# A change to a kernel

A Trainium2 kernel in Tile. Each change is traced through the code before it is run; then its result is given, and at the end why.

## The inputs

From the reference program:

~~~python
D_MODEL = 1024
BATCH = 1
SEQ = 1024
DEPTH = 1
N_HEADS = 8
QK_NOPE_DIM = 64
QK_ROPE_DIM = 32
V_HEAD_DIM = 64
Q_LORA_RANK = 384
KV_LORA_RANK = 256
ROPE_BASE = 10000.0
Q_BLOCK = 128
QK_DIM = QK_NOPE_DIM + QK_ROPE_DIM
ATTN_WIDTH = N_HEADS * V_HEAD_DIM
CONV_CHANNELS = 512
CONV_KERNEL = 31
N_GROUPS = 4
EXPERTS_PER_GROUP = 8
TOP_K_IN_GROUP = 2
D_EXPERT = 128
EPS = 1e-6
SPLIT_POINTS = tuple(int(v) for v in np.cumsum([Q_LORA_RANK, KV_LORA_RANK, QK_ROPE_DIM, 2 * CONV_CHANNELS]))
IN_COLS = Q_LORA_RANK + KV_LORA_RANK + QK_ROPE_DIM + 2 * CONV_CHANNELS + 2 * D_MODEL
kernel_name = "hybrid_mla_conformer_hmoe_adaln"
_drawn_inputs = setup_inputs
def setup_inputs(seed: int = 0) -> dict:
    key = jax.random.key(seed)
    ks = iter(jax.random.split(key, 32))
    L, D = DEPTH, D_MODEL
    def nrm(shape, scale):
        return jax.random.normal(next(ks), shape, jnp.float32) * scale
    x = nrm((BATCH, SEQ, D), 1.0)
    c = nrm((BATCH, D), 1.0)
    offsets = jax.random.randint(next(ks), (BATCH, 1), 0, 1024, dtype=jnp.int32)
    positions = offsets + jnp.arange(SEQ, dtype=jnp.int32)[None, :]
    G, E, F = N_GROUPS, EXPERTS_PER_GROUP, D_EXPERT
    return {
        "x": x, "c": c, "positions": positions,
        "ada_w": nrm((L, D, 6 * D), 0.5 * D ** -0.5),
        "ada_b": nrm((L, 6 * D), 0.02),
        "norm1_g": 1.0 + nrm((L, D), 0.02),
        "norm2_g": 1.0 + nrm((L, D), 0.02),
        "w_in": nrm((L, D, IN_COLS), D ** -0.5),
        "q_norm_g": 1.0 + nrm((L, Q_LORA_RANK), 0.02),
        "w_uq": nrm((L, Q_LORA_RANK, N_HEADS * QK_DIM), Q_LORA_RANK ** -0.5),
        "kv_norm_g": 1.0 + nrm((L, KV_LORA_RANK), 0.02),
        "w_ukv": nrm((L, KV_LORA_RANK, N_HEADS * (QK_NOPE_DIM + V_HEAD_DIM)), KV_LORA_RANK ** -0.5),
        "w_o_attn": nrm((L, ATTN_WIDTH, D), ATTN_WIDTH ** -0.5),
        "conv_w": nrm((L, CONV_KERNEL, CONV_CHANNELS), CONV_KERNEL ** -0.5),
        "conv_b": nrm((L, CONV_CHANNELS), 0.02),
        "conv_ln_g": 1.0 + nrm((L, CONV_CHANNELS), 0.02),
        "conv_ln_b": nrm((L, CONV_CHANNELS), 0.02),
        "w_conv_out": nrm((L, CONV_CHANNELS, D), CONV_CHANNELS ** -0.5),
        "w_out": nrm((L, D, D), D ** -0.5),
        "router_group_w": nrm((L, D, G), D ** -0.5),
        "router_group_b": nrm((L, G), 0.01),
        "router_expert_w": nrm((L, D, G * E), D ** -0.5),
        "router_expert_b": nrm((L, G * E), 0.01),
        "expert_w_gate": nrm((L, G, E, D, F), D ** -0.5),
        "expert_w_up": nrm((L, G, E, D, F), D ** -0.5),
        "expert_w_down": nrm((L, G, E, F, D), F ** -0.5),
        "final_norm_g": 1.0 + nrm((D,), 0.02),
    }
def setup_inputs(seed=0):
    import zlib
    import numpy as np
    out = dict(_drawn_inputs(seed))
    spreads = {}
    factors = {'ada_b': 3.121,
     'norm1_g': 8.0,
     'norm2_g': 5.187,
     'q_norm_g': 8.0,
     'w_uq': 2.967,
     'kv_norm_g': 8.0,
     'conv_b': 8.0,
     'conv_ln_g': 8.0,
     'conv_ln_b': 8.0,
     'router_group_b': 8.0,
     'router_expert_b': 8.0,
     'final_norm_g': 2.799}
    for name, (base, spread) in spreads.items():
        noise = np.random.default_rng([zlib.crc32(name.encode()), seed]).standard_normal(out[name].shape)
        drawn = base * np.exp(spread * noise) if base else spread * noise
        out[name] = __import__('jax').numpy.asarray(drawn.astype(out[name].dtype))
    for name, factor in factors.items():
        out[name] = (out[name] * factor).astype(out[name].dtype)
    return out
~~~

## The kernel

This version passes the check below. Parts that the changes do not touch are left out, as marked.

~~~python
import math
from contextlib import ExitStack
from fractions import Fraction
import numpy as np
import concourse.bass as bass
import concourse.tile as tile
from concourse import mybir
from concourse.bass import ds
from concourse.masks import make_identity
from concourse._compat import with_exitstack
F32 = mybir.dt.float32
F32R = mybir.dt.float32r
# ... lines 13 to 16 left out
OP = mybir.AluOpType
# ... lines 18 to 20 left out
P = 128
T = 1024
D = 1024
NT = T // P
KD = D // P
H = 8
DN = 64
DR = 32
DQ = DN + DR
DV = 64
QL = 384
KL = 256
# ... lines 33 to 40 left out
SCALE = DQ ** -0.5
# ... lines 42 to 44 left out
def hybrid_layer(ctx: ExitStack, tc: tile.TileContext, x, c, positions, ada_w, ada_b, norm1_g,
# ... lines 46 to 50 left out
    V, A, G, PE, SY = nc.vector, nc.scalar, nc.gpsimd, nc.tensor, nc.sync
# ... lines 52 to 57 left out
    def open_pool(name, side=None, space=None, bufs=1):
        kw = dict(name=name, bufs=bufs, reuse_waits="tile")
        if side:
            kw["side"] = side
        if space is not None:
            kw["space"] = space
        st = ExitStack()
        return st.enter_context(tc.tile_pool(**kw)), st
    consts, _s = open_pool("consts", "left")
# ... lines 67 to 70 left out
    def bank(name, tag, bufs):
        return psum.tile([P, 512], F32, name=name, tag=tag, bufs=bufs)
# ... lines 73 to 84 left out
    def f32(ap):
        return ap.bitcast(F32)
    def mm3(ps, lh, ll, rh, rl, first, last):
        PE.matmul(ps, lh, rh, start=first, stop=False)
        PE.matmul(ps, lh, rl, start=False, stop=False)
        PE.matmul(ps, ll, rh, start=False, stop=last)
# ... lines 91 to 94 left out
        V.tensor_single_scalar(di, h.bitcast(I32), 1, op=OP.arith_shift_right)
# ... lines 96 to 118 left out
    ident = consts.tile([P, P], F32, name="ident")
# ... lines 120 to 122 left out
    G.iota(iota_i, pattern=[[1, P]], base=0, channel_multiplier=0)
# ... lines 124 to 126 left out
    G.iota(pidx_i, pattern=[[0, 1]], base=0, channel_multiplier=1)
# ... lines 128 to 130 left out
    V.tensor_scalar(tri, iota_f, pidx, None, op0=OP.is_gt)
# ... lines 132 to 152 left out
    def column_vectors():
        pt = ps_tr("pcols")
        PE.transpose(pt[:, :NR], rows[:NR, :], ident[:NR, :NR])
        V.tensor_copy(cols, pt[:, :NR])
    def conv_columns():
        pt = ps_tr("pcw")
# ... lines 159 to 184 left out
        def nearest(dst, src, unit, scale=None):
# ... lines 186 to 210 left out
        V.tensor_tensor(tt, tt, r, op=OP.subtract)
# ... lines 212 to 221 left out
        A.activation(cs_t, c_sb, AF.Tanh, scale=0.5)
        V.scalar_tensor_tensor(cact, cs_t, 1.0, c_sb, op0=OP.add, op1=OP.mult)
# ... lines 224 to 229 left out
        V.tensor_single_scalar(tmp, src, 16, op=OP.arith_shift_right)
        V.tensor_copy(hi, tmp)
        V.tensor_single_scalar(tmp, src, 65535, op=OP.bitwise_and)
# ... lines 233 to 236 left out
        V.tensor_scalar(dst, tmp, 0.0, NEG, op0=OP.is_gt, op1=OP.mult)
# ... lines 238 to 243 left out
        pr = pro.tile([1, 2, NT], F32, name="pos_r")
# ... lines 245 to 259 left out
    hT = [[hpool.tile([P, KD, 512], F32R, name=f"hT{n}{s}") for s in "hl"] for n in range(2)]
# ... lines 261 to 276 left out
    def x_square(t):
        n, i = divmod(t, 4)
        A.activation(hT[n][1][:, 2 * i:2 * i + 2].rearrange("p a b -> p (a b)"), xts[t], AF.Square,
                     accum_out=ms[:, t:t + 1])
# ... lines 281 to 320 left out
    def ada_steps(j, k0, k1):
        acc = ada_accs(j)[0]
        for k in range(k0, k1):
            w, c1 = adaw_[j][k // 4][:, k % 4], cact[:, k:k + 1]
# ... lines 325 to 329 left out
    def ada_pool(j):
        acc = ada_accs(j)[1]
        for k in range(KS, KD):
            w, c1 = adaw_[j][k // 4][:, k % 4], cact[:, k:k + 1]
            to = acc if k == KS else w
            if k in AK:
                A.activation(to, w, AF.Copy, scale=c1)
            else:
                G.tensor_scalar(to, w, c1, 0.0, op0=OP.mult, op1=OP.add)
            if k > KS:
                G.tensor_tensor(acc, acc, w, op=OP.add)
    def ada_products(j):
        yield from ada_steps(j, 0, KS)
        V.tensor_tensor(ada_acc[j][0], ada_acc[j][0], ada_acc[j][1], op=OP.add)
    ada_ps = {}
    def ada_sum(j):
        ada_ps[j] = ps_o(f"pf{j}")
        for b in range(2):
            PE.matmul(ada_ps[j][:, b:b + 1], ada_acc[j][0][:, b], ones_c, start=True, stop=True)
# ... lines 349 to 359 left out
    def ada_block(b):
        acc = sb.tile([P, D], F32, name=f"acc{b}", tag="acc", bufs=1)
        for k in range(KD):
            w = sb.tile([P, D], F32, name=f"aw{b}{k}", tag="aw", bufs=4)
            SY.dma_start(w, adaw[:, k, b])
            if k == 0:
                V.tensor_scalar_mul(acc, w, cact[:, 0:1])
            else:
                V.scalar_tensor_tensor(acc, w, cact[:, k:k + 1], acc, op0=OP.mult, op1=OP.add)
        p = ps_o(f"pa{b}")
        for j in range(KD):
            PE.matmul(p[:, j:j + 1], acc[:, j * P:(j + 1) * P], ones_c, start=True, stop=True)
        V.tensor_tensor(ada[:, 8 * b:8 * b + 8], p[:, :KD],
                        cols[:, R_AB + 8 * b:R_AB + 8 * b + 8], op=OP.add)
    def lo_part(lo, full, hi):
        G.tensor_tensor(lo, full, f32(hi), op=OP.subtract)
    def h_lo(n, k):
        lo_part(hT[n][1][:, k], xn[n, k], hT[n][0][:, k])
    def w_split(w, hi, lo):
        A.copy(hi, w)
# ... lines 380 to 399 left out
    UW = T + CK - 1
    u, cacc = [], []
    for j in range(4):
        ut = cvp.tile([P, UW], F32, name=f"u{j}", tag="cu", bufs=4)
        G.memset(ut[:, :CK - 1], 0.0)
        u.append(ut)
    def glu(j, n, pa, pb):
        th = sa.tile([P, 512], F32, name=f"th{j}{n}", tag="th", bufs=2)
        A.activation(th, pb, AF.Tanh, scale=0.5)
# ... lines 409 to 413 left out
    order_s.enter_context(tc.manual_schedule(engines={mybir.EngineType.SP}))
    order_t = ExitStack()
    order_t.enter_context(tc.manual_schedule())
# ... lines 417 to 446 left out
    def second_half(k):
        p = x_trans(1, k)
        A.activation(xn[1, k], p, AF.Identity, scale=s1[:, k:k + 1], bias=ada[:, k:k + 1])
        A.copy(hT[1][0][:, k], xn[1, k])
# ... lines 451 to 454 left out
    for k in range(1, KD + 1):
# ... lines 456 to 466 left out
        if k == 4:
            streams.append(x_norm(4, 8))
# ... lines 469 to 471 left out
        A.copy(hT[0][0][:, k - 1], xn[0, k - 1])
# ... lines 473 to 497 left out
    def conv_taps(j, k0, k1):
        if k0 == 0:
            cacc.append(cvp.tile([P, UW], F32, name=f"cacc{j}", tag="ca", bufs=4))
        a = cacc[j][:, :T]
        for k in range(k0, k1):
            if k == 0:
                V.tensor_scalar(a, u[j][:, :T], cw[:, j, 0:1], cols[:, R_CB + j:R_CB + j + 1],
                                op0=OP.mult, op1=OP.add)
            else:
                V.scalar_tensor_tensor(a, u[j][:, k:k + T], cw[:, j, k:k + 1], a,
# ... lines 508 to 511 left out
    NL = QL + KL + DR
    sl, sl_s = open_pool("sl", "right")
    wl = []
    for k in range(KD):
        w = sa.tile([P, NL], F32, name=f"wl{k}", tag="raw", bufs=3)
        SY.dma_start(w, w_in2[k * P:(k + 1) * P, :NL])
        hi = sl.tile([P, NL], F32R, name=f"wlh{k}")
        lo = sl.tile([P, NL], F32R, name=f"wll{k}")
        A.copy(hi, w)
        G.tensor_tensor(lo, w, f32(hi), op=OP.subtract)
        wl.append((hi, lo))
    for t in range(NT):
        n, i = divmod(t, 4)
        z = sa.tile([P, NL], F32, name=f"z{t}", tag="th", bufs=2)
        for c0, c1 in ((0, QL), (QL, NL)):
            p = ps_mm(f"pz{t}{c0}")
            for k in range(KD):
                hh, hl = (hT[n][s][:, k, i * P:(i + 1) * P] for s in range(2))
                mm3(p[:, :c1 - c0], hh, hl, wl[k][0][:, c0:c1], wl[k][1][:, c0:c1], k == 0, k == KD - 1)
            A.copy(z[:, c0:c1], p[:, :c1 - c0])
        A.dma_start(lscr[t * P:(t + 1) * P, :], z)
    sl_s.close()
    sb, sb_s = open_pool("sb2", "right")
    s2row = consts.tile([P, 32], F32, name="s2row")
    def ada_rest():
# ... lines 537 to 541 left out
        PE.transpose(p[:32, :P], s2row, ident)
# ... lines 543 to 545 left out
    bst = consts.tile([P, NT, 6], F32, name="bst")
    mv = consts.tile([P, NT, 2], F32, name="mv")
    vv = consts.tile([P, NT], F32, name="vv")
    cs = []
    def conv_stats():
        tokn = [sb.tile([P, CC], F32, name=f"tokn{t}", tag="xn", bufs=8) for t in range(NT)]
        for t in range(NT):
            p = ps_tr(f"cT{t}")
            for j in range(4):
                PE.transpose(p[:, j * P:(j + 1) * P], cacc[j][:, t * P:(t + 1) * P], ident)
            V.bn_stats(bst[:, t], p)
            V.bn_aggr(mv[:, t], bst[:, t])
            A.copy(tokn[t], p)
        V.tensor_copy(vv, mv[:, :, 1])
        rsqrt(rstd, vv, 1.0, EPS)
        for t in range(NT):
            V.tensor_scalar(tokn[t], tokn[t], mv[:, t, 0:1], rstd[:, t:t + 1],
                            op0=OP.subtract, op1=OP.mult)
        for j in range(4):
            ch = cvp.tile([P, T], F32R, name=f"csh{j}", tag="cu", bufs=4)
            cl = cvp.tile([P, T], F32R, name=f"csl{j}", tag="ca", bufs=4)
            cs.append((ch, cl))
        return tokn
    def conv_act(n, tokn):
        for j in range(4):
            ch, cl = cs[j]
            p = ps_tr(f"cB{j}{n}")
            for i in range(4):
                PE.transpose(p[:, i * P:(i + 1) * P], tokn[4 * n + i][:, j * P:(j + 1) * P], ident)
# ... lines 575 to 578 left out
            A.activation(th, xg, AF.Tanh, scale=0.5)
            V.scalar_tensor_tensor(xg, th, 1.0, xg, op0=OP.add, op1=OP.mult)
            sl = slice(n * 512, (n + 1) * 512)
            A.activation(ch[:, sl], xg, AF.Copy, scale=0.5)
            V.scalar_tensor_tensor(cl[:, sl], xg, 0.5, f32(ch[:, sl]), op0=OP.mult, op1=OP.subtract)
    for m in range(16):
        w = w_cols(f"wg{m}", C0 + 2 * CC + m * P)
        for n in range(2):
            p = proj(w, n, f"pg{m}{n}")
            gt = sa.tile([P, 512], F32, name=f"gt{m}{n}", tag="gt", bufs=2)
            A.activation(gt, p, AF.Tanh, scale=0.5)
# ... lines 590 to 599 left out
    sc, sc_s = open_pool("sc", "right")
    lnp, lnp_s = open_pool("lnp", "right")
    sa_s.close()
    hpool_s.close()
    sp, sp_s = open_pool("sp", "left")
    ctx.enter_context(sp_s)
    slot_of = {}
    def slot(name, i, shape, dt=F32):
        pool, n_ = slot_of[i]
        return pool.tile(shape, dt, name=name, tag=n_, bufs=1)
    def add_slots(letter, pool, n_):
        for i in range(n_):
            slot_of[f"{letter}{i}"] = (pool, f"{letter}{i}")
    add_slots("S", sp, 18)
    lp, lp_s = open_pool("lp", "left")
    latT = [[lp.tile([P, 5, 512], F32R, name=f"lat{n}{s}") for s in "hl"] for n in range(2)]
    def rope(eng, dst, src, cosb, sinb, tmp):
# ... lines 617 to 620 left out
        eng.tensor_tensor(dst[:, :NF], a[:, 0], b[:, 1], op=OP.subtract)
        eng.tensor_tensor(dst[:, NF:], a[:, 1], b[:, 0], op=OP.add)
    def lat_small(tg, pool):
        return [pool.tile([P, NT, w], F32, name=f"{tg}{nm}") for nm, w in (("kpe", DR), ("lss", 2), ("lrs", 2))]
    def load_lat(tg, pool, small, alloc, bank_, latT, halves):
        kpe, lss, lrs = small
        for n in halves:
            ln = []
            for i in range(4):
                t = 4 * n + i
                w = alloc(f"{tg}ln{t}")
                SY.dma_start(w, lscr[t * P:(t + 1) * P, :])
                for s, (c0, c1) in enumerate(((0, QL), (QL, QL + KL))):
                    A.activation(latT[n][0][:, i, :c1 - c0], w[:, c0:c1], AF.Square,
                                 scale=(1.0, (QL / KL) ** 0.5)[s], accum_out=lss[:, t, s:s + 1])
                ln.append(w)
            t4 = slice(4 * n, 4 * n + 4)
            rsqrt(lrs[:, t4].rearrange("p t s -> p (t s)"), lss[:, t4].rearrange("p t s -> p (t s)"),
                  1.0 / QL, EPS)
            for i in range(4):
                t = 4 * n + i
                w = ln[i]
                rt = pool.tile([P, 2, 2, NF], F32, name=f"{tg}rt{t}", tag="rt", bufs=2)
                rope(G, kpe[:, t], w[:, QL + KL:], cosT[:, t], sinT[:, t], rt)
                A.activation(w[:, :QL], w[:, :QL], AF.Copy, scale=lrs[:, t, 0:1])
                V.tensor_scalar_mul(w[:, QL:QL + KL], w[:, QL:QL + KL], lrs[:, t, 1:2])
            for cc in range(5):
                p = bank_(f"{tg}lT{n}{cc}")
                for i in range(4):
                    PE.transpose(p[:, i * P:(i + 1) * P], ln[i][:, cc * P:(cc + 1) * P], ident)
                A.copy(latT[n][0][:, cc], p)
                V.tensor_tensor(latT[n][1][:, cc], p, f32(latT[n][0][:, cc]), op=OP.subtract)
    def conv_out(m):
# ... lines 654 to 657 left out
        A.copy(wh, w)
        G.tensor_tensor(wlo, w, f32(wh), op=OP.subtract)
# ... lines 660 to 667 left out
            SY.dma_start(mscr[m][:, sl_], g)
    lsm = lat_small("m", lp)
    kpe = lsm[0]
    for n in range(2):
        conv_out(n)
        load_lat("m", lp, lsm, lambda nm: lnp.tile([P, NL], F32, name=nm, tag="ln", bufs=4), ps_tr, latT, (n,))
    gneg = consts.tile([P, 3], F32, name="gneg")
    V.tensor_scalar_mul(gneg, cols[:, R_QG:R_QG + 3], -1.0)
    wq = []
    for k in range(3):
        w = lnp.tile([P, H // 2, 2, DQ], F32, name=f"wuq{k}", tag="raw", bufs=1)
        SY.dma_start(w.rearrange("p a b d -> p (a b d)"), w_uq[0][k * P:(k + 1) * P, :])
        hi = slot(f"wqh{k}", f"S{10 + 2 * k}", [P, H, P], F32R)
        lo = slot(f"wql{k}", f"S{11 + 2 * k}", [P, H, P], F32R)
        tmp = lnp.tile([P, H // 2, 2, P], F32, name=f"wqt{k}", tag="wt", bufs=1)
        g, gm = cols[:, R_QG + k:R_QG + k + 1], gneg[:, k:k + 1]
        HF = DR // 2
        for par in range(2):
            o_n, o_p = (0, DN) if par == 0 else (DN, 0)
            src_, dst_ = w[:, :, par], tmp[:, :, par]
            A.activation(dst_[:, :, o_n:o_n + DN], src_[:, :, :DN], AF.Copy, scale=g)
            A.activation(dst_[:, :, o_p:o_p + DR], src_[:, :, DN:], AF.Copy, scale=g)
            V.tensor_scalar_mul(dst_[:, :, o_p + DR:o_p + DR + HF], src_[:, :, DN + HF:], gm)
            V.tensor_scalar_mul(dst_[:, :, o_p + DR + HF:o_p + 2 * DR], src_[:, :, DN:DN + HF], g)
        flat = tmp.rearrange("p a b d -> p (a b) d")
        A.copy(hi, flat)
        G.tensor_tensor(lo, flat, f32(hi), op=OP.subtract)
        wq.append((hi, lo))
        conv_out(2 + k)
    wk = [slot(f"wk{s}", f"S{16 + i}", [P, 2, H, DN], F32R) for i, s in enumerate("hl")]
    wv = [slot(f"wv{s}", f"S{6 + i}", [P, 2, H, DV], F32R) for i, s in enumerate("hl")]
    for k in range(2):
        w = lnp.tile([P, H, DN + DV], F32, name=f"wukv{k}", tag="wt", bufs=1)
        SY.dma_start(w.rearrange("p h e -> p (h e)"), w_ukv[0][k * P:(k + 1) * P, :])
        g = cols[:, R_KG + k:R_KG + k + 1]
        for (hi, lo), o in ((wk, 0), (wv, DN)):
            A.activation(hi[:, k], w[:, :, o:o + DN], AF.Copy, scale=g)
            V.scalar_tensor_tensor(lo[:, k], w[:, :, o:o + DN], g, f32(hi[:, k]), op0=OP.mult, op1=OP.subtract)
    tabs = [slot(f"tab{s}", f"S{4 + i}", [P, T]) for i, s in enumerate("eo")]
    for n in range(2):
        tok3 = lnp.tile([P, 4, 3 * DN], F32, name=f"tok3{n}", tag="raw", bufs=1)
        V.memset(tok3, 1.0)
        for i, tb in enumerate((cosT, cosT, sinT, sinT)):
            V.tensor_copy(tok3[:, :, DN + i * NF:DN + (i + 1) * NF], tb[:, 4 * n:4 * n + 4])
        for par in range(2):
            p = ps_tr(f"tb{par}{n}")
            for i in range(4):
                PE.transpose(p[:, i * P:(i + 1) * P], tok3[:, i, par * DN:par * DN + P], ident)
            A.copy(tabs[par][:, n * 512:(n + 1) * 512], p)
    for m in range(5, KD):
        conv_out(m)
    lnp_s.close()
# ... lines 720 to 725 stand in the diff
    HB = 512
    zer = aw.tile([P, HB], BF16, name="zer")
    V.memset(zer, 0.0)
    def pe_rows(par):
        return slice(DN, P) if par == 0 else slice(0, DN)
    def fill_kpe(tg, kpe, tmp, tiles):
        V.tensor_copy(tmp.rearrange("p t (r d) -> p t r d", d=DR),
                      kpe[:, :, None, :].to_broadcast([P, NT, P // DR, DR]))
        for n in range(2):
            p = bank(f"{tg}kp{n}", "up", 2)
            for i in range(4):
                PE.transpose(p[:, i * P:(i + 1) * P], tmp[:, 4 * n + i], ident)
            for par, hi, lo in tiles[n]:
                r = pe_rows(par)
                A.copy(hi[r], p[r])
                V.tensor_tensor(lo[r], p[r], f32(hi[r]), op=OP.subtract)
    def proj_keys(tg, pr, n, latT, pair):
        p = bank(f"{tg}uk{pr}{n}", "up", 2)
        for k in range(2):
            w = [wk[s][:, k, 2 * pr:2 * pr + 2].rearrange("p h e -> p (h e)") for s in range(2)]
            mm3(p, w[0], w[1], latT[n][0][:, 3 + k], latT[n][1][:, 3 + k], k == 0, k == 1)
        for par in range(2):
            r = slice(par * DN, (par + 1) * DN)
            hi, lo = pair[par]
            A.copy(hi[r], p[r])
            V.tensor_tensor(lo[r], p[r], f32(hi[r]), op=OP.subtract)
    def proj_query(tg, h, n, latT, q, v):
        p = bank(f"{tg}uq{h}{n}", "up", 2)
        for k in range(3):
            mm3(p, wq[k][0][:, h], wq[k][1][:, h], latT[n][0][:, k], latT[n][1][:, k], k == 0, k == 2)
# ... lines 756 to 764 stand in the diff
            w = min(HB, L - c0)
            p = bank(f"{nm}S{c0}", "S", 3)
            kh, kl = kT[c0 // HB]
            mm3(p[:, :w], q[0][:, qs], q[1][:, qs], kh[:, :w], kl[:, :w], True, True)
            for a0, a1, mk in mask(c0, c0 + w):
                V.tensor_tensor_reduce(s[:, a0:a1], p[:, a0 - c0:a1 - c0], mk, scale=1.0, scalar=-3.0e38,
                                       op0=OP.add, op1=OP.max, accum_out=m[:, nm_:nm_ + 1])
                nm_ += 1
# ... lines 773 to 779 stand in the diff
            p = bank(f"{nm}pp{b0}", "pp", 2)
            for b in range(b0, b1):
                PE.transpose(p[:, (b - b0) * P:(b - b0 + 1) * P], s[:, b * P:(b + 1) * P], ident)
            A.copy(pT[:, b0 * P:b1 * P], p[:, :(b1 - b0) * P])
    def values(pr, i, nb, pTs, po):
        for b in range(nb):
# ... lines 786 to 817 stand in the diff
        next_query(par, 0)
    Vp = [slot(f"V{i}", f"S{i}", [P, 2, H, DV]) for i in range(4)]
    Vt = [Vp[t // 2][:, t % 2] for t in range(NT)]
    for t in range(NT):
        n, i = divmod(t, 4)
        p = bank(f"uv{t}", "S", 3)
        for k in range(2):
            lh, ll = (latT[n][s][:, 3 + k, i * P:(i + 1) * P] for s in range(2))
            mm3(p, lh, ll, wv[0][:, k].rearrange("p h e -> p (h e)"), wv[1][:, k].rearrange("p h e -> p (h e)"),
                k == 0, k == 1)
# ... lines 828 to 834 stand in the diff
    for pr in range(H // 2):
        for n in range(2):
            u0 = 16 * pr + 8 * n
            if n == 0:
                jobs = [(0, lambda pr=pr: next_query(2 * pr, 1)), (2, lambda pr=pr: proj_keys("m", pr, 1, latT, kb1)),
                        (4, lambda pr=pr: next_query(2 * pr + 1, 1))]
            elif pr + 1 < H // 2:
                jobs = [(0, lambda pr=pr + 1: next_query(2 * pr, 0)),
                        (2, lambda pr=pr + 1: proj_keys("m", pr, 0, latT, kb0[pr % 2])),
                        (4, lambda pr=pr + 1: next_query(2 * pr + 1, 0))]
            else:
                jobs = []
            for d, f in jobs:
# ... lines 848 to 864 stand in the diff
            if 0 <= v < NU:
                transposed(f"u{v}", units[v][2] + 1, *st[v])
            v = u - AV
# ... lines 868 to 882 stand in the diff
    ctx.enter_context(wp_s)
    add_slots("W", wp, 9)
    wov_ = []
    for k in range(4):
        w = slot(f"wp{k}", "W8", [P, D])
        SY.dma_start(w, w_o_attn[0][k * P:(k + 1) * P, :])
        hi = slot(f"wph{k}", f"W{2 * k}", [P, D], F32R)
        lo = slot(f"wpl{k}", f"W{2 * k + 1}", [P, D], F32R)
        A.copy(hi, w)
        G.tensor_tensor(lo, w, f32(hi), op=OP.subtract)
        wov_.append((hi, lo))
    vreg = nc.values_load(vflag[0:1, 0:1], min_val=0, max_val=1)
    with tc.If(vreg > 0):
        fb, fb_s = open_pool("fb", "right")
        def fbig(name, tag, bufs=1, dt=F32):
            return fb.tile([P, T], dt, name="f" + name, tag=tag, bufs=bufs)
        flat_ = [[fb.tile([P, 5, 512], F32R, name=f"flat{n}{s}") for s in "hl"] for n in range(2)]
# ... lines 900 to 906 stand in the diff
        fk = [[fb.tile([P, 2, 512], F32R, name=f"fk{n}{par}", tag="k", bufs=4) for par in range(2)] for n in range(2)]
        fk = [[[w[:, s] for s in range(2)] for w in fk[n]] for n in range(2)]
        fill_kpe("f", fsm[0], fbig("kp4", "s").rearrange("p (t c) -> p t c", c=P),
                 [[(par, *fk[n][par]) for par in range(2)] for n in range(2)])
        for pr in range(H // 2):
            for n in range(2):
                proj_keys("f", pr, n, flat_, fk[n])
            for n in range(2):
# ... lines 915 to 923 stand in the diff
                    pTs = []
                    for par in range(2):
# ... lines 926 to 938 stand in the diff
    xp, xp_s = open_pool("xp", "right")
# ... lines 940 to 954 stand in the diff
        SY.dma_start(t_, bass.AP(tensor=a.tensor, offset=a.offset, ap=[[0, P], [1, D]]))
        return t_
    NR_ = 8 + E
    GP = 8
    rw = xp.tile([P, KD, NR_], F32, name="rw")
    rws = xp.tile([P, KD, NR_], F32, name="rws")
    G.memset(rw, 0.0)
    with nc.allow_non_contiguous_dma(reason="router weights have narrow rows"):
        SY.dma_start(rw[:, :, :NG], router_group_w[0].rearrange("(k p) g -> p k g", p=P))
        SY.dma_start(rw[:, :, GP:], router_expert_w[0].rearrange("(k p) g -> p k g", p=P))
    rb = xp.tile([P, NR_], F32, name="rb")
    V.memset(rb, -3.0e38)
    for ap, a0, n_ in ((router_group_b, 0, NG), (router_expert_b, GP, E)):
        SY.dma_start(rb[:, a0:a0 + n_], bass.AP(tensor=ap.tensor, offset=ap.offset, ap=[[0, P], [1, n_]]))
    V.tensor_tensor(rws, rw, s2row[:, 16:24][:, :, None].to_broadcast([P, KD, NR_]), op=OP.mult)
    shm = slot("shm", "S4", [P, KD, P])
    pcr = bank("pcr", "lg", 1)
    for k in range(KD):
        A.copy(shm[:, k], s2row[:, 8 + k:9 + k].to_broadcast([P, P]))
        PE.matmul(pcr[:, :NR_], shm[:, k], rw[:, k], start=(k == 0), stop=(k == KD - 1))
    V.tensor_tensor(rb, rb, pcr[:, :NR_], op=OP.add)
    gt1b = bc_row("gt1b", "S3", 0)
    wov = []
    def split_wout(k, s_hi, s_lo):
        raw = slot(f"wor{k}", f"S{4 + k % 2}", [P, D])
        SY.dma_start(raw, w_out[0][k * P:(k + 1) * P, :])
        (V if k % 2 else G).tensor_tensor(raw, raw, gt1b, op=OP.mult)
        hi, lo = slot(f"woh{k}", s_hi, [P, D], F32R), slot(f"wol{k}", s_lo, [P, D], F32R)
        A.copy(hi, raw)
        V.tensor_tensor(lo, raw, f32(hi), op=OP.subtract)
        wov.append((hi, lo))
    yT = {}
    for n in range(2):
        for m in range(KD):
            yt = slot(f"y{m}{n}", f"R{8 + m}" if n == 0 else f"S{10 + m}", [P, 2, 512], F32R)
            hi, lo = yT[m, n] = (yt[:, 0], yt[:, 1])
            sl_ = slice(n * 512, (n + 1) * 512)
            gm_ = slot(f"gm{m}{n}", f"S{(8 * n + m) % 3}", [P, 2, 512])
            g = gm_[:, 0]
            SY.dma_start(g, gscr[m][:, sl_])
            SY.dma_start(gm_[:, 1], mscr[m][:, sl_])
            p = bank(f"pm{m}{n}", "mm", 4)
            for k in range(4):
                mm3(p, wov_[k][0][:, m * P:(m + 1) * P], wov_[k][1][:, m * P:(m + 1) * P],
                    aT[k, n][0], aT[k, n][1], k == 0, k == 3)
            V.scalar_tensor_tensor(g, g, 1.0, p, op0=OP.add, op1=OP.mult)
            G.tensor_tensor(g, g, gm_[:, 1], op=OP.add)
            A.activation(hi, g, AF.Copy, scale=0.5)
            V.scalar_tensor_tensor(lo, g, 0.5, f32(hi), op0=OP.mult, op1=OP.subtract)
            if n == 0 and m % 2:
                k = m // 2
                split_wout(k, *((("R16", "R17"), ("R18", "R19"), ("S6", "S7"), ("S8", "S9"))[k]))
        for k in (4, 5) if n == 0 else (6, 7):
            split_wout(k, f"R{2 * k - 8}", f"R{2 * k - 7}")
# ... lines 1009 to 1017 left out
    for t in range(NT):
        for s in range(2):
            G.tensor_scalar(vals[:, t, s, 0:1], pidx, float(t * P + 1), None, op0=OP.add)
    tab = bank("tab", "tab", 1)
    def sm(name, shape, dt=F32):
        return xp.tile([P] + shape, dt, name=name, tag=name, bufs=2)
    cns, route_end = {}, [None, None]
    def route(t, p, rst):
        lg = sm("lg", [NR_])
        V.scalar_tensor_tensor(lg, p, rst, rb, op0=OP.mult, op1=OP.add)
        g8, gi, e8, ei = sm("g8", [8]), sm("gi", [8], U32), sm("e8", [8]), sm("ei", [8], U32)
        V.max(g8, lg[:, :GP])
        V.max_index(gi, g8, lg[:, :GP])
        goh = sm("goh", [NG])
        V.tensor_scalar(goh, iota_f[:, :NG], gi[:, 0:1], None, op0=OP.is_equal)
        pr = sm("pr", [NG, NE])
        V.tensor_tensor(pr, lg[:, GP:].rearrange("p (g e) -> p g e", e=NE),
                        goh[:, :, None].to_broadcast([P, NG, NE]), op=OP.mult)
        es = sm("es", [NE])
# ... lines 1037 to 1039 left out
        oh = sm("oh", [2, NE])
        for s in range(2):
            V.tensor_scalar(oh[:, s], iota_f[:, :NE], ei[:, s:s + 1], None, op0=OP.is_equal)
        V.tensor_tensor(ohs[:, t].rearrange("p s (g e) -> p s g e", e=NE),
                        goh[:, None, :, None].to_broadcast([P, 2, NG, NE]),
                        oh[:, :, None, :].to_broadcast([P, 2, NG, NE]), op=OP.mult)
        cn = sm("cn", [E], BF16)
        V.tensor_tensor(cn, ohs[:, t, 0], ohs[:, t, 1], op=OP.add)
        cns[t] = cn
        sc_ = sm("sc", [4])
        ngm, zg, p2 = (sc_[:, i:i + 1] for i in range(3))
        w1, w2 = vals[:, t, 0, 1:2], vals[:, t, 1, 1:2]
        eg4 = sm("eg4", [NG])
        V.tensor_scalar_mul(ngm, g8[:, 0:1], -1.0)
        A.activation(eg4, lg[:, :NG], AF.Exp, bias=ngm, accum_out=zg)
        route_end[0] = A.activation(p2, e8[:, 0:1], AF.Exp, scale=-1.0, bias=e8[:, 1:2]).ins
        V.scalar_tensor_tensor(w1, p2, 1.0, zg, op0=OP.add, op1=OP.mult)
        V.reciprocal(w1, w1)
        V.tensor_tensor(w2, p2, w1, op=OP.mult)
    def ranks_of(t):
        prk = bank(f"rk{t}", "lg", 1)
        PE.matmul(prk[:, :E], tri, cns[t], start=True, stop=False)
        PE.matmul(prk[:, :E], ones_b, cum, start=False, stop=True)
        V.tensor_tensor(cum, cum, cns[t], op=OP.add)
        for s in range(2):
            jk = sm(f"jk{s}", [E])
            V.scalar_tensor_tensor(jk, ohs[:, t, s], 1.0, prk[:, :E], op0=OP.mult, op1=OP.mult,
                                   accum_out=ranks[:, t, s:s + 1])
    def table_step(pt_, t, iot):
        am = sm("am", [2, P])
        V.tensor_tensor(am, iot[:, None, :].to_broadcast([P, 2, P]),
                        ranks[:, t, :, None].to_broadcast([P, 2, P]), op=OP.is_equal)
        bv = sm("bv", [2, 3, E])
        V.tensor_tensor(bv, ohs[:, t, :, None, :].to_broadcast([P, 2, 3, E]),
                        vals[:, t, :, :, None].to_broadcast([P, 2, 3, E]), op=OP.mult)
        for s in range(2):
            PE.matmul(pt_, am[:, s], bv[:, s].rearrange("p a e -> p (a e)"), start=(t == 0 and s == 0),
                      stop=(t == NT - 1 and s == 1))
    seq = ([f"W{i}" for i in (4, 5, 6, 7, 8, 3, 1, 2)] + [f"R{i}" for i in range(8, 16)]
# ... lines 1079 to 1081 left out
    for j in range(NS, 3 * E):
        seq.append(seq[min((j - NS) * (3 * E - LEAD - 1) // (3 * E - NS - 1), j - LAG)])
    raws = {}
    def load_expert(nm, places, wg_ap, wu_ap, wd_ap, after=()):
        r = [slot(f"r{q}{nm}", places[j], [P, D]) for j, q in enumerate("gud")]
        for j, a in enumerate(after):
# ... lines 1088 to 1093 left out
    def load_e(e, after=None):
# ... lines 1095 to 1105 left out
    def x1_load(t):
        x1s[t] = slot(f"x1_{t}", f"S{(t + 1) % 3}", [P, D])
        x1_in.append(SY.dma_start(x1s[t], x2[t * P:(t + 1) * P, :]).ins)
# ... lines 1109 to 1115 left out
    def trans_half(t, n):
        sl_ = slice(n * 512, (n + 1) * 512)
        if n == 0:
            x1T[t] = slot(f"x1T{t}", ("S5", "W0")[t % 2], [P, D])
        p = bank(f"x1p{t}{n}", "tr", 2)
        for i in range(4):
            k = 4 * n + i
            PE.transpose(p[:, i * P:(i + 1) * P], x1s[t][:, k * P:(k + 1) * P], ident)
        A.copy(x1T[t][:, sl_], p)
        junk = slot(f"junk{t}{n}", "S4", [P, 512])
        A.activation(junk, x1s[t][:, sl_], AF.Square, accum_out=ms2[:, t, n:n + 1])
    def scale_tile(t):
        V.tensor_tensor(ms2[:, t, 0:1], ms2[:, t, 0:1], ms2[:, t, 1:2], op=OP.add)
        c1 = slice(t, t + 1)
        rsqrt(rst2[:, c1], ms2[:, t, 0:1], 1.0 / D, EPS)
        for s in range(2):
            A.copy(vals[:, t, s, 2:3], rst2[:, c1])
    def logits_half(t, n):
        if n == 0:
            lgs[t] = bank(f"lgp{t}", *(("lg", 1) if t < NT - 1 else ("mm", 4)))
        for k in range(4 * n, 4 * n + 4):
            PE.matmul(lgs[t][:, :NR_], x1T[t][:, k * P:(k + 1) * P], rws[:, k], start=(k == 0), stop=(k == KD - 1))
    order = [(t, n, k) for t in range(NT - 2) for n in range(2) for k in range(KD)]
    KH, KM = 2, 4
    MAN = {mybir.EngineType.PE}
# ... lines 1141 to 1145 left out
    for rel, n, f in ((0, 0, lambda t: add_half(t, 0)), (2, 0, lambda t: trans_half(t, 0)),
# ... lines 1147 to 1151 left out
        for t in range(NT):
            events.setdefault(order.index((t, n, KD - 1)) + 1 + rel, []).append((f, t))
# ... lines 1154 to 1156 left out
    with tc.manual_schedule(engines=MAN):
        for i in range(max(events) + 1):
# ... lines 1159 to 1163 left out
            if i < len(order):
                t, n, k = order[i]
                if (t, n) not in pss:
                    pss[t, n] = bank(f"po{t}{n}", "mm", 4)
# ... lines 1168 to 1182 left out
    pc = bank("pcnt", "lg", 1)
    PE.matmul(pc[:, :E], ones_b, cum, start=True, stop=True)
# ... lines 1185 to 1190 left out
    V.tensor_single_scalar(nbk, nbk, 7, op=OP.arith_shift_right)
    psum_s.close()
    psum, psum_s = open_pool("psum4", space=PSUM)
    xgs = [slot(f"xg{i}", f"S{i}", [P, D]) for i in (0, 4, 1, 2)]
    NX = len(xgs)
    gathers = []
    for w in xgs[:NX - 1]:
        G.memset(w, 0.0)
    cnt = [0]
    hids = [consts.tile([P, P], F32, name=f"hid{i}", tag=t) for i, t in enumerate(("cosT", "sinT"))]
    hdr = slot("hdr", "S16", [P, 2, 2, P], F32R)
    def expert(nm, xb, raw, src, wcol, rcol, keep=None):
        i_ = cnt[0]
        cnt[0] += 1
        if i_ == NX - 1:
            with tc.issue_after(gathers[-1]):
                G.memset(xb, 0.0)
        g_ = G.indirect_dma_start(out=xb, out_offset=None, in_=xscr,
                             in_offset=bass.IndirectOffsetOnAxis(ap=src, axis=0),
                             bounds_check=T - 1, oob_is_err=False)
        gathers.append(g_.ins)
        yield
        rg, ru, rd = raw()
        rdh, rdl = (slot(f"rd{s}{nm}", f"R{2 + 2 * (i_ % 2) + j}", [P, D], F32R) for j, s in enumerate("hl"))
        if i_ < 2:
            with tc.issue_after(route_end[0]):
                A.copy(rdh, rd)
            with tc.issue_after(route_end[1]):
                V.tensor_tensor(rdl, rd, f32(rdh), op=OP.subtract)
        else:
            A.copy(rdh, rd)
            V.tensor_tensor(rdl, rd, f32(rdh), op=OP.subtract)
        A.activation(xb, xb, AF.Copy, scale=rcol)
        xT = slot(f"xT{nm}", ("S5", "W0")[i_ % 2], [P, D])
        xv = xb.rearrange("t (p k) -> t k p", k=KD)
        for q in range(2):
            p = bank(f"xp{nm}{q}", "tr", 2)
            for i in range(4):
                k = 4 * q + i
                c, ks = slice(i * P, (i + 1) * P), slice(k * P, (k + 1) * P)
                PE.transpose(p[:, c], xv[:, k, :], ident)
            for i in range(4):
# ... lines 1233 to 1237 left out
                else:
                    A.activation(xT[:, ks], p[:, c], AF.Identity, scale=h2c[:, 0, k:k + 1], bias=h2c[:, 1, k:k + 1])
        yield
        pa = bank(f"pe{nm}", "pe", 2)
        for o, w in ((0, rg), (P, ru)):
            for k in range(KD):
                ks = slice(k * P, (k + 1) * P)
                PE.matmul(pa[:, o:o + P], w[:, ks], xT[:, ks], start=(k == 0), stop=(k == KD - 1))
        hid = hids[i_ % 2]
        hdh, hdl = (hdr[:, i_ % 2, j] for j in range(2))
        A.activation(hid, pa[:, :P], AF.Tanh, scale=0.5)
        V.scalar_tensor_tensor(hid, hid, 1.0, pa[:, :P], op0=OP.add, op1=OP.mult)
        V.tensor_tensor(hid, hid, pa[:, P:2 * P], op=OP.mult)
        A.copy(hdh, hid)
        V.tensor_tensor(hdl, hid, f32(hdh), op=OP.subtract)
        yield
        ob = slot(f"ob{nm}", ("R6", "R7", "S17")[i_ % 3], [P, D])
        for n in range(2):
            sl_ = slice(n * 512, (n + 1) * 512)
            p = bank(f"pd{nm}{n}", "pd", 4)
            mm3(p, hdh, hdl, rdh[:, sl_], rdl[:, sl_], True, True)
            V.scalar_tensor_tensor(ob[:, sl_], p, wcol, gt2b[:, sl_], op0=OP.mult, op1=OP.mult)
            if keep:
                kept_last[0] = A.copy(keep[0][:, sl_], ob[:, sl_]).ins
                V.tensor_tensor(keep[1][:, sl_], ob[:, sl_], f32(keep[0][:, sl_]), op=OP.subtract)
        if keep:
            return
        G.indirect_dma_start(out=yscr, out_offset=bass.IndirectOffsetOnAxis(ap=src, axis=0),
                             in_=ob, in_offset=None, bounds_check=T - 1, oob_is_err=False,
                             compute_op=OP.add)
    last = {}
    for j, w in enumerate(seq[:3 * E]):
# ... lines 1270 to 1274 left out
    def keep_slots(e):
        kept[e] = [slot(f"{nm}{e}", next(free), [P, D], F32R) for nm in ("kh", "kl", "km")]
        at = xp.tile([P, NT], F32, name=f"at{e}", tag="at", bufs=1)
        V.tensor_scalar(at, iota_f[:, :NT], -float(P), srcf[:, e:e + 1], op0=OP.mult, op1=OP.add)
        V.tensor_tensor(kept[e][2].rearrange("p (t q) -> p t q", q=P), iota_f[:, None, :].to_broadcast([P, NT, P]),
                        at[:, :, None].to_broadcast([P, NT, P]), op=OP.is_equal)
# ... lines 1281 to 1295 left out
    gfin = slot("gfin", next(free), [P, D])
# ... lines 1297 to 1299 left out
    r0 = [slot(*a, [P, D]) for a in r0]
    r1 = [slot(f"r1{t}", next(free), [P, D]) for t in range(NT)]
# ... lines 1302 to 1308 left out
    def sum_square(t):
        c = slice(t, t + 1)
        A.activation(r1[t], r0[t], AF.Square, accum_out=ms3[:, c])
        A.activation(rt3[:, c], ms3[:, c], AF.Sqrt, scale=1.0 / D, bias=eps_c)
    def scale_steps(t):
        c = slice(t, t + 1)
        V.tensor_scalar(ms3[:, c], ms3[:, c], -0.5 / D, -0.5 * EPS, op0=OP.mult, op1=OP.add)
        V.reciprocal(rst3[:, c], rt3[:, c])
        V.scalar_tensor_tensor(rt3[:, c], rst3[:, c], ms3[:, c], rst3[:, c], op0=OP.mult, op1=OP.mult)
        V.scalar_tensor_tensor(rst3[:, c], rt3[:, c], 1.5, rst3[:, c], op0=OP.add, op1=OP.mult)
    def pre(t):
        if t in SPLIT:
            G.tensor_tensor(r1[t], r0[t], gfin, op=OP.mult)
    def finish(t):
        if t in SPLIT:
            A.activation(r1[t], r1[t], AF.Copy, scale=rst3[:, t:t + 1])
# ... lines 1325 to 1330 left out
    with tc.manual_schedule(engines={mybir.EngineType.PE}):
        for t in range(NT + 1):
            if t < NT:
                for n in range(2):
                    p = bank(f"pk{t}{n}", "pd", 4)
# ... lines 1336 to 1356 left out
        V.tensor_scalar(iot, iot, float(P), None, op0=OP.add)
# ... lines 1358 to 1371 left out
        V.tensor_scalar(top, top, 0.0, None, op0=OP.is_gt)
        V.tensor_reduce(n_x, top, axis=AX.X, op=OP.add)
# ... lines 1374 to 1401 left out
def kernel(**inputs):
# ... lines 1403 to 1409 left out
    for name in _INS:
        a = _np.ascontiguousarray(inputs[name])
        arrays[f"in_{name}_dram"] = a
        args.append(nc.dram_tensor(f"in_{name}_dram", a.shape, _mybir.dt.from_np(a.dtype), kind="ExternalInput").ap())
    for i, (shape, dtype) in enumerate(_OUTS):
        dt = _mybir.dt.from_np(_np.dtype(dtype))
        args.append(nc.dram_tensor(f"out_{i}_dram", shape, dt, kind="ExternalOutput").ap())
# ... lines 1417 to 1421 left out
~~~

## The check

Each version is built for the chip and then run in the instruction-level simulator with its race detector on. The run must end, and the outputs must be finite and agree with the reference within bounds. A version can fail by a data race, a semaphore race, a deadlock, NaN or inf, wrong values, a read of memory that it has not written, or a refusal by the build. The simulator fills memory that was never written with NaN and refuses most reads of bytes that still belong to an earlier tile. Tile gives a tile its slot at its first write; tiles of one tag take their slots in the order in which the code first writes them, while other ready work may be reordered; a deadlock over slots is found when the kernel is built.

## Change 1, to the kernel above

~~~diff
--- before.py
+++ after.py
@@ -720,6 +720,10 @@
     sc_s.close()
     cvp_s.close()
     pro_s.close()
+    rp0, rp0_s = open_pool("rp0", "right")
+    ctx.enter_context(rp0_s)
+    for i in range(4):
+        slot_of[f"R{i}"] = (rp0, f"R{i}")
     aw, aw_s = open_pool("aw", "right")
     psum_s.close()
     psum, psum_s = open_pool("psum2", space=PSUM)
@@ -756,9 +760,9 @@
         V.tensor_tensor(v, p, tabs[h % 2][:, n * 512:(n + 1) * 512], op=OP.mult)
         A.copy(q[0], v)
         G.tensor_tensor(q[1], v, f32(q[0]), op=OP.subtract)
-    def softmax(nm, i, q, kT, nb, s, mask, rsum):
+    def softmax(nm, i, q, kT, nb, s, mask):
         L = nb * P
-        m = consts.tile([P, 4], F32, name=f"{nm}m", tag="mx", bufs=4)
+        m = consts.tile([P, 5], F32, name=f"{nm}m", tag="mx", bufs=5)
         qs = slice(i % 4 * P, (i % 4 + 1) * P)
         nm_ = 0
         for c0 in range(0, L, HB):
@@ -773,7 +777,10 @@
         if nm_ == 3:
             V.tensor_tensor(m[:, 1:2], m[:, 1:2], m[:, 2:3], op=OP.max)
         V.tensor_scalar(m[:, 3:4], m[:, 0:1], m[:, min(nm_, 2) - 1:min(nm_, 2)], -SCALE, op0=OP.max, op1=OP.mult)
-        A.activation(s[:, :L], s[:, :L], AF.Exp, scale=SCALE, bias=m[:, 3:4], accum_out=rsum)
+        rs = m[:, 4:5]
+        A.activation(s[:, :L], s[:, :L], AF.Exp, scale=SCALE, bias=m[:, 3:4], accum_out=rs)
+        V.reciprocal(rs, rs)
+        G.tensor_scalar(s[:, :L], s[:, :L], rs, 0.0, op0=OP.mult, op1=OP.add)
     def transposed(nm, nb, s, pT):
         for b0 in range(0, nb, 4):
             b1 = min(nb, b0 + 4)
@@ -786,32 +793,35 @@
             for par in range(2):
                 PE.matmul(po[par * DV:(par + 1) * DV, i % 4 * P:(i % 4 + 1) * P], Vt[b][:, 2 * pr + par],
                           pTs[par][:, b * P:(b + 1) * P], start=(b == 0), stop=(b == nb - 1))
-    def head_sums(tg, pr, n):
-        return consts.tile([P, 4, 2], F32, name=f"{tg}rs{pr}{n}", tag="rs", bufs=2)
-    def take(pr, n, po, rs, rb):
+    def take(pr, n, po):
         A.copy(attT[pr][:, n * 512:(n + 1) * 512], po)
-        V.reciprocal(rs, rs)
-        G.tensor_copy(rb.rearrange("p i (h d) -> p i h d", d=DV), rs[:, :, :, None].to_broadcast([P, 4, 2, DV]))
-    def divide(tg, pr, n, rb):
-        p = bank(f"{tg}rT{pr}{n}", "up", 2)
-        for i in range(4):
-            PE.transpose(p[:, i * P:(i + 1) * P], rb[:, i], ident)
-        a = attT[pr][:, n * 512:(n + 1) * 512]
-        V.tensor_tensor(a, a, p, op=OP.mult)
+    def split_att(cc, n):
+        at = aT[cc, n]
+        src_ = attT[cc][:, n * 512:(n + 1) * 512]
+        A.copy(at[0], src_)
+        V.tensor_tensor(at[1], src_, f32(at[0]), op=OP.subtract)
     def causal(i):
         def mask(c0, c1):
             d0 = i * P
             r = [(c0, min(c1, d0), zer[:, :min(c1, d0) - c0])] if d0 > c0 else []
             return r + ([(d0, c1, mdiag[:, i])] if c1 > d0 else [])
         return mask
-    kb0 = [[[aw.tile([P, 512], F32R, name=f"kb{b}{par}{s}") for s in "hl"] for par in range(2)] for b in range(2)]
+    kb0 = [[], []]
+    for par in range(2):
+        w = slot(f"kb0{par}", f"R{par}", [P, 2, 512], F32R)
+        kb0[0].append([w[:, s] for s in range(2)])
+        kb0[1].append([aw.tile([P, 512], F32R, name=f"kb1{par}{s}") for s in "hl"])
     kb1 = [[aw.tile([P, 512], F32R, name=f"kc{par}{s}") for s in "hl"] for par in range(2)]
     kp4 = slot("kp4", "S8", [P, NT, P])
     fill_kpe("m", kpe, kp4, [[(par, *kb0[b][par]) for b in range(2) for par in range(2)],
                              [(par, *kb1[par]) for par in range(2)]])
     qb = {}
     def next_query(h, n):
-        qb[h, n] = [aw.tile([P, 512], F32R, name=f"q{s}{h}{n}", tag=f"q{s}{n}", bufs=2) for s in "hl"]
+        if n:
+            qb[h, n] = [aw.tile([P, 512], F32R, name=f"q{s}{h}", tag=f"q{s}", bufs=2) for s in "hl"]
+        else:
+            w = slot(f"q0{h}", f"R{2 + h % 2}", [P, 2, 512], F32R)
+            qb[h, n] = [w[:, s] for s in range(2)]
         proj_query("m", h, n, latT, qb[h, n], aw.tile([P, 512], F32, name=f"qv{h}{n}", tag="qv", bufs=2))
     proj_keys("m", 0, 0, latT, kb0[0])
     for par in range(2):
@@ -828,7 +838,7 @@
         A.copy(Vt[t].rearrange("p h e -> p (h e)"), p)
     attT = [slot(f"att{i}", f"S{6 + i}", [P, T]) for i in range(4)]
     ORDER = ((3, 0, 2, 1), (7, 4, 6, 5))
-    AT, AV, AD = 3, 5, 8
+    AT, AV = 4, 6
     units = [(pr, n, i, par) for pr in range(H // 2) for n in range(2) for i in ORDER[n] for par in range(2)]
     NU = len(units)
     side = {}
@@ -848,17 +858,20 @@
                 side.setdefault(u0 + d, []).append(f)
     st = {}
     acc = {}
+    aT = {}
+    def early_split():
+        for cc in range(4):
+            at = slot(f"at{cc}0", f"R{cc}", [P, 2, 512], F32R)
+            aT[cc, 0] = (at[:, 0], at[:, 1])
+            split_att(cc, 0)
     with tc.manual_schedule(engines={mybir.EngineType.PE}):
-        for u in range(NU + AD + 1):
+        for u in range(NU + AV):
             if u < NU:
                 pr, n, i, par = units[u]
-                if u % 8 == 0:
-                    acc[pr, n] = [None, head_sums("m", pr, n)]
-                st[u] = (aw.tile([P, T], F32, name=f"s{u}", tag="sm", bufs=4),
+                st[u] = (aw.tile([P, T], F32, name=f"s{u}", tag="sm", bufs=5),
                          aw.tile([P, T], F32, name=f"pT{u}", tag="pt", bufs=4))
                 kT = [kb0[pr % 2][par], kb1[par]]
-                softmax(f"u{u}", i, qb[2 * pr + par, n], kT, i + 1, st[u][0], causal(i),
-                        acc[pr, n][1][:, i % 4, par:par + 1])
+                softmax(f"u{u}", i, qb[2 * pr + par, n], kT, i + 1, st[u][0], causal(i))
                 for f in side.get(u, ()):
                     f()
             v = u - AT
@@ -868,15 +881,12 @@
             if 0 <= v < NU and v % 2:
                 pr, n, i, _ = units[v]
                 if v % 8 == 1:
-                    acc[pr, n][0] = bank(f"mo{pr}{n}", "o", 1)
-                values(pr, i, i + 1, [st[v - 1][1], st[v][1]], acc[pr, n][0])
+                    acc[pr, n] = bank(f"mo{pr}{n}", "o", 1)
+                values(pr, i, i + 1, [st[v - 1][1], st[v][1]], acc[pr, n])
                 if v % 8 == 7:
-                    acc[pr, n].append(aw.tile([P, 4, P], F32, name=f"rb{pr}{n}", tag="rb", bufs=1))
-                    take(pr, n, *acc[pr, n])
-            v = u - AD
-            if 0 <= v < NU and v % 8 == 7:
-                pr, n = units[v][:2]
-                divide("m", pr, n, acc[pr, n][2])
+                    take(pr, n, acc[pr, n])
+                    if (pr, n) == (H // 2 - 1, 0):
+                        early_split()
     aw_s.close()
     lp_s.close()
     wp, wp_s = open_pool("wp", "left")
@@ -900,7 +910,7 @@
         fsm = lat_small("f", fb)
         load_lat("f", fb, fsm, lambda nm: fb.tile([P, NL], F32, name=nm, tag="k", bufs=4),
                  lambda nm: bank(nm, "up", 2), flat_, range(2))
-        pbh, pbl = fbig("bh", "bh"), fbig("bl", "bl")
+        pbh, pbl = (slot(f"fb{s}", f"R{i}", [P, T]) for i, s in enumerate("hl"))
         pbi, pbt = fbig("bi", "s", 1, I32), fbig("bt", "pt", 2, I32)
         SY.dma_start(pbi, pos_row)
         int_halves(pbh, pbl, pbi, pbt)
@@ -915,9 +925,10 @@
                 fq = []
                 for par in range(2):
                     h = 2 * pr + par
-                    fq.append([fb.tile([P, 512], F32R, name=f"fq{s}{h}{n}", tag="q" + s, bufs=2) for s in "hl"])
-                    proj_query("f", h, n, flat_, fq[par], fb.tile([P, 512], F32, name=f"fv{h}{n}", tag="rb", bufs=1))
-                po, rs = bank(f"fo{pr}{n}", "o", 1), head_sums("f", pr, n)
+                    w = slot(f"fq{h}{n}", f"R{2 + par}", [P, 2, 512], F32R)
+                    fq.append([w[:, s] for s in range(2)])
+                    proj_query("f", h, n, flat_, fq[par], fb.tile([P, 512], F32, name=f"fv{h}{n}", tag="qv", bufs=1))
+                po = bank(f"fo{pr}{n}", "o", 1)
                 for i in range(4 * n, 4 * n + 4):
                     mk = fbig(f"mk{pr}{i}", "mk")
                     later_than(mk, pbh, pbl, i, mk)
@@ -926,13 +937,13 @@
                         nm = f"f{pr}{i}{par}"
                         s = fbig("s" + nm, "s")
                         softmax(nm, i, fq[par], [fk[c][par] for c in range(2)], NT, s,
-                                lambda c0, c1: [(c0, c1, mk[:, c0:c1])], rs[:, i % 4, par:par + 1])
+                                lambda c0, c1: [(c0, c1, mk[:, c0:c1])])
                         pTs.append(fbig("pT" + nm, "pt", 2))
                         transposed(nm, NT, s, pTs[par])
                     values(pr, i, NT, pTs, po)
-                rb = fb.tile([P, 4, P], F32, name=f"frb{pr}{n}", tag="rb", bufs=1)
-                take(pr, n, po, rs, rb)
-                divide("f", pr, n, rb)
+                take(pr, n, po)
+        for cc in range(4):
+            split_att(cc, 0)
         fb_s.close()
     psum_s.close()
     psum, psum_s = open_pool("psum3", space=PSUM)
@@ -940,15 +951,12 @@
     ctx.enter_context(xp_s)
     rp, rp_s = open_pool("rp", "right")
     ctx.enter_context(rp_s)
-    add_slots("R", rp, 20)
-    aT = {}
-    for n in range(2):
-        for cc in range(4):
-            at = slot(f"at{cc}{n}", f"R{4 * n + cc}", [P, 2, 512], F32R)
-            aT[cc, n] = (at[:, 0], at[:, 1])
-            src_ = attT[cc][:, n * 512:(n + 1) * 512]
-            A.copy(at[:, 0], src_)
-            V.tensor_tensor(at[:, 1], src_, f32(at[:, 0]), op=OP.subtract)
+    for i in range(4, 20):
+        slot_of[f"R{i}"] = (rp, f"R{i}")
+    for cc in range(4):
+        at = slot(f"at{cc}1", f"R{4 + cc}", [P, 2, 512], F32R)
+        aT[cc, 1] = (at[:, 0], at[:, 1])
+        split_att(cc, 1)
     def bc_row(name, sl_, r):
         t_ = slot(name, sl_, [P, D])
         a = adascr[8 * r:8 * r + 8, :]
~~~

### Trace

1. The hunks, in order.
   - A new pool `rp0` on the right, opened below `aw`, with tags R0 to R3 (`slot_of`, bufs=1) and left open to the end.
   - `softmax` drops `rsum`. Tile `m` becomes [P, 5] with 5 buffers, and a reciprocal plus a GpSimd multiply on `s` are added.
   - `head_sums` and `divide` go, `take` shrinks, and `split_att` is new.
   - `kb0[0]` moves to R0/R1. The n=0 queries move to R2/R3. The n=1 queries keep tags qh/ql with two buffers.
   - `AT, AV` become 4, 6 and `AD` goes. Tag `sm` has 5 buffers. `early_split` puts `at{cc}0` in R0 to R3.
   - In the `tc.If` block, `pbh`, `pbl` go to R0/R1 and `fq` to R2/R3. The `fv` tag changes, and `split_att(cc, 0)` runs at the end.
   - `rp` holds R4 to R19, and only the n=1 halves of `aT` are made after it opens.

2. Pool nesting. `rp0` opens after `sc_s.close()` and stays under `aw`, then `fb`, then `xp` and `rp`. Each of those closes or opens above it, so the right side remains a stack. R0 to R3 have a pool before `kb0` asks for one. This closes.

3. Space. `aw` loses 8192 bytes of keys, 8192 of queries and 2048 of `rb`, and gains 4096 for a fifth `sm`. `rp0` adds 16384. Net growth of `aw` and `rp0` together is 2048 bytes. In `fb`, two 4096-byte tiles and four 2048-byte query buffers leave, against the 16384 outside: about zero. Later, 16 plus 4 slots equal the former 20. The full total cannot be formed from the printed lines, and the growth is small.

4. Softmax operands. `rs = m[:, 4:5]` is written by `accum_out=rs` on ScalarE, inverted on VectorE, then read as a pointer scalar by `G.tensor_scalar(s[:, :L], s[:, :L], rs, 0.0, ...)`. All of it is SBUF, which the Trainium skill's PSUM page allows for GpSimd, since only PSUM is closed to that engine. Column 4 is new and columns 0 to 3 keep their use. Tile orders the three engines through `m` and `s`. The row maximum is subtracted, so each sum is at least about 1, and scaling rows of `s` before the transpose equals dividing the output later. This closes.

5. Is a ring too short with AT=4, AV=6?
   - u=0 to 4 write s0 to s4. At u=4 `transposed` reads s0. At u=5, s5 takes s0's slot, whose last read came one trip earlier. Five buffers suffice.
   - pT0 is first written at u=4 and pT1 at u=5. At u=7 pT3 is written, then v=1 reads pT0 and pT1. At u=8 pT4 takes pT0's slot. Four suffice.
   - The last trip is u=NU+5=69, with v=63, odd and 7 mod 8, so `take(3, 1)` runs. Every unit is consumed.

6. Do the one-buffer queries collide? `next_query(2, 0)` runs at u=8 and takes R2 from h=0, n=0, last read by a score matmul at u=6 at the latest. `next_query(3, 0)` at u=12 takes R3 from h=1, last read by u=7. Middle trip: h=4 at u=24, against h=2's last read by u=22. For n=1, h=2 at u=16 takes the slot of h=0, last read by u=14. All are behind.

7. Does `early_split` take a live tile? It runs when v=55, at u=61. `kb0[0]` serves pr=0 and 2, so its last read is at u=47. The R2/R3 queries for h=6, 7 are last read by u=55. Both tags' earlier tiles have no later reader. `attT[cc][:, :512]` is written for all cc, the last by the `take(3, 0)` just before. So `at00`, `at10`, `at20`, `at30` are first written there and hold R0, R1, R2, R3, one buffer each.

8. Who else asks for R0 to R3 while those four live? The fallback block has `pbh, pbl = (slot(f"fb{s}", f"R{i}", [P, T]) ...)`, first written by `int_halves(pbh, pbl, pbi, pbt)`. It also has `slot(f"fq{h}{n}", f"R{2 + par}", ...)`, first written in `proj_query`. These are new tiles on the same one-buffer tags, later in code order, so each needs the earlier `at` tile's release.

9. When can `at00` be released? A release depends on every accessor of the tile. Its accessors are `early_split`, then `split_att(cc, 0)` at the end of the If block, which fetches `at = aT[cc, n]`. That is the same tile object, with no new `slot` call. After that come the merge matmuls, `mm3(p, wov_[k][0]..., aT[k, n][0], aT[k, n][1], ...)` for n=0, after the block.

10. Can the cycle be broken by reordering?
    - `fbh` waits for `at00`'s release.
    - That release waits for `split_att(0, 0)` inside the block and for the merge matmuls after it.
    - `split_att(0, 0)` rewrites from `attT[0]`, which the block's `take` writes, after softmax has used masks from `later_than(mk, pbh, pbl, ...)`, which need `fbh`.
    - The matmuls read what the block writes, and instructions outside an If cannot be interleaved into it.
    
    So `fbh` waits on work that itself needs `fbh`. R2 repeats this: `fq00` waits on `at20`, whose rewrite waits on the scores from `fq00`.

11. Does it matter that the branch may not be taken? The slot assignment covers the body of the If whatever `vreg` holds at run time, so the cycle exists for any positions. Re-deriving the split at the block's end treats R0 to R3 as scratch over a tile that is still live. That would be sound as data movement on one buffer, but here it crosses separate tiles of one tag.

12. Remaining places. `at{cc}1` goes to R4 to R7 in `rp`, opened just before, with sources written by `take(pr, 1)`. The later R0 to R3 users in `split_wout` for k=4, 5 come after the n=0 matmuls and would be fine.

13. Weighing. The rings, operands and query slots all hold. The slot cycle between `at00`..`at30` and `fbh`, `fbl`, `fq` exists on every schedule and is met while the kernel is built, before any value is computed. The forecast is a slot deadlock found at build time.

Verdict before the run: it deadlocks (chance of passing: 6 in 100).

### Result

The version deadlocked.

~~~text
DeadlockException: Deadlock detected!
Tile fbh_6289 (needed by I-6295, InstTensorCopy from kernel.py::231) is waiting for a slot of tag 'R0' of pool 'rp0' (bufs=1); all of that tag's slots are held by at00_5866.
Tile fkp4_6302 (needed by I-6303, InstTensorCopy from kernel.py::736) is waiting for a slot of tag 's' of pool 'fb' (bufs=1); all of that tag's slots are held by fbi_6291.
If the tiles on a line above must be live at the same time, raise bufs= for their tag or give some of them another tag.
  line 1425, in kernel: with _tile.TileContext(nc, schedule_with_timeline_sim=True) as tc:
~~~

## Trying a fix

Steps 8 to 10 found this fault: `fbh` asks `rp0` for `R0` (`bufs=1`), which `at00` holds until the merge. The printed code repeats it for `fbl` and both `fq` tags. The `fkp4` line only follows, as `fbi` waits for `fbh`. Repair: `fbh` and `fbl` move to tag `k`, and the fallback's first-half keys and its queries reuse the live `at` tiles.

~~~diff
--- before.py
+++ after.py
@@ -911,10 +911,10 @@
         load_lat("f", fb, fsm, lambda nm: fb.tile([P, NL], F32, name=nm, tag="k", bufs=4),
                  lambda nm: bank(nm, "up", 2), flat_, range(2))
-        pbh, pbl = (slot(f"fb{s}", f"R{i}", [P, T]) for i, s in enumerate("hl"))
+        pbh, pbl = fbig("bh", "k", 4), fbig("bl", "k", 4)
         pbi, pbt = fbig("bi", "s", 1, I32), fbig("bt", "pt", 2, I32)
         SY.dma_start(pbi, pos_row)
         int_halves(pbh, pbl, pbi, pbt)
-        fk = [[fb.tile([P, 2, 512], F32R, name=f"fk{n}{par}", tag="k", bufs=4) for par in range(2)] for n in range(2)]
-        fk = [[[w[:, s] for s in range(2)] for w in fk[n]] for n in range(2)]
+        fk = [fb.tile([P, 2, 512], F32R, name=f"fk1{par}", tag="k", bufs=4) for par in range(2)]
+        fk = [[aT[par, 0] for par in range(2)], [[w[:, s] for s in range(2)] for w in fk]]
         fill_kpe("f", fsm[0], fbig("kp4", "s").rearrange("p (t c) -> p t c", c=P),
                  [[(par, *fk[n][par]) for par in range(2)] for n in range(2)])
@@ -926,6 +926,5 @@
                 for par in range(2):
                     h = 2 * pr + par
-                    w = slot(f"fq{h}{n}", f"R{2 + par}", [P, 2, 512], F32R)
-                    fq.append([w[:, s] for s in range(2)])
+                    fq.append(aT[2 + par, 0])
                     proj_query("f", h, n, flat_, fq[par], fb.tile([P, 512], F32, name=f"fv{h}{n}", tag="qv", bufs=1))
                 po = bank(f"fo{pr}{n}", "o", 1)
~~~

The fallback now asks for no new tile of R0 to R3: first-half keys and queries overwrite the `at` tiles, which `split_att` rebuilds. Tag `k` ends with `fbh`, `fbl` and two key tiles in four buffers, after the eight `ln` tiles can leave, so `fb` does not grow. The new risk is carrying rewritten `at` tiles across the If, as `attT` already does. A space or value fault hidden by the deadlock remains possible. Chance of passing: 82 in 100.

The patched version passed the check.

The pass confirms that the slot cycle is gone. It need not have run the fallback: the inputs' `positions` rise by one along the sequence, and the lines that set `vflag` are left out. That the `at` tiles can hold the fallback's first-half keys and its queries, and are rebuilt rightly, therefore rests on reading the code. The pass does not test the three edits apart, and the patched version was not run on a chip. The patch cures the fault for the check and keeps the change. It gives up an overlap: `fbh` and `fbl` now wait for `ln` tiles to leave tag `k`. The printed code shows no other place to mend.

## Why change 1 failed

The rule that decides it is Tile's: a tile keeps its slot until every accessor in the code is done, those after the If block included. Before the change, the `at` tiles were first written after the block, in `rp`, while `pbh`, `pbl` and the fallback queries had tags of their own in `fb`. None of the fallback's tiles was then requested on a tag that an `at` tile held.

On a chip. The build stops while the instructions are being ordered, so no program exists and nothing reaches a chip.

The trace in hindsight. The forecast was right, and by the real cause; steps 8 to 10 decided it. The message confirms the R0 half. The R2 half in step 10 is not named there and was not run alone, though the repair removes it too. Step 1 has one false detail that changes nothing: the n=1 queries keep their two buffers, but their tags change from `qh1`, `ql1` to `qh`, `ql`.

The recounts agree: 2048 bytes of growth in `aw` and `rp0`, last trip u=69 with v=63, `early_split` at u=61, and last reads at u=47 and u=55. The patched version keeps the rings, query slots and GpSimd multiply of steps 4 to 7, so its pass supports those closings in the simulator. Step 3 left the full space total open; the patched version, which leaves the `fb` total as the change had it, fits.

To carry over. When a tile takes the last free buffer of its tag and still has accessors later in the code, look for every new tile requested on that tag in between, conditional blocks included, and check whether the old tile's remaining accessors depend on the new one, or come after an If block inside which the new one is requested. Reusing the same tile object as scratch differs from asking for another tile on its tag.
